# A change to a kernel

A Trainium2 kernel in raw Bass. Each change is traced through the code before it is run; then its result is given, and at the end why.

## The inputs

From the reference program:

~~~python
D_MODEL = 1024
BATCH = 1
SEQ = 1024
DEPTH = 1
DEC_BATCH = 8
DEC_SEQ = 4
PAST_LEN = 8192
PAGE_SIZE = 128
HEAD_DIM = 64
H_A = D_MODEL // 2 // HEAD_DIM
H_B = D_MODEL // 2 // HEAD_DIM
G_B = 2
R_B = H_B // G_B
H_TOTAL = H_A + H_B
D_MIX = H_TOTAL * HEAD_DIM
DILATED_PATTERNS = ((128, 1), (512, 4), (2048, 16))
A_WINDOW = 2048
BAND_BLOCK = 128
NSA_BLOCK = 64
NSA_TOPN = 16
NSA_WINDOW = 512
SEL_QCHUNK = 32
FORCE_SCORE = 1e4
N_BUCKETS = 32
BUCKET_MAX_DIST = 2048
D_FF = 2816
CONV_W = 3
EPS = 1e-6
NEG = -1e30
ATT_SCALE = HEAD_DIM ** -0.5
IN_SPLITS = (H_A * HEAD_DIM, H_A * HEAD_DIM, H_A * HEAD_DIM, H_B * HEAD_DIM) + (G_B * HEAD_DIM,) * 6 + (3 * H_B,)
N_IN = sum(IN_SPLITS)
kernel_name = 'hybrid_dilated_nsa_convffn_step'
~~~

The reference program's inputs, by name, type and shape:

~~~text
x_prompt: float32 [1, 1024, 1024]
x_sample: float32 [8, 4, 1024]
cache_a_k: float32 [1, 8, 2048, 8, 64]
cache_a_v: float32 [1, 8, 2048, 8, 64]
cache_win_k: float32 [1, 8, 512, 2, 64]
cache_win_v: float32 [1, 8, 512, 2, 64]
cache_cmp_k: float32 [1, 640, 128, 2, 64]
cache_cmp_v: float32 [1, 640, 128, 2, 64]
cache_slc_k: float32 [1, 640, 128, 2, 64]
cache_slc_v: float32 [1, 640, 128, 2, 64]
state_conv: float32 [1, 8, 2, 5632]
page_table: int32 [8, 64]
norm_attn: float32 [1, 1024]
w_in: float32 [1, 1024, 2840]
rel_bias: float32 [32, 16]
pe_cmp_k: float32 [1, 64, 64]
w_cmp_k1: float32 [1, 4096, 64]
w_cmp_k2: float32 [1, 64, 64]
pe_cmp_v: float32 [1, 64, 64]
w_cmp_v1: float32 [1, 4096, 64]
w_cmp_v2: float32 [1, 64, 64]
w_out: float32 [1, 1024, 1024]
norm_ffn: float32 [1, 1024]
w_up: float32 [1, 1024, 5632]
conv_w: float32 [1, 3, 5632]
conv_b: float32 [1, 5632]
w_down: float32 [1, 2816, 1024]
norm_final: float32 [1024]
~~~

## The kernel

This version passes the check below. Parts that the changes do not touch are left out, as marked.

~~~python
from contextlib import ExitStack
import numpy as np
import concourse.bass as bass
from concourse import mybir
F32 = mybir.dt.float32
I32 = mybir.dt.int32
ALU = mybir.AluOpType
ACT = mybir.ActivationFunctionType
AXX = mybir.AxisListType.X
P = 128
D = 1024
KC = D // P
SEQ = 1024
NB, NT = 8, 4
# ... lines 15 to 17 left out
HD = 64
HA = HB = 8
PAST = 8192
PAGE = 128
NPAGE = PAST // PAGE
POOL = NB * NPAGE * 5 // 4
# ... lines 24 to 31 left out
SLEN = 8704
# ... lines 33 to 40 left out
    def sb(self, name, shape, dt=F32):
        return self.stack.enter_context(self.nc.sbuf_tensor(f"{self.stage}_{name}", shape, dt))
    def ps(self, name, shape):
        return self.stack.enter_context(self.nc.psum_tensor(f"{self.stage}_{name}", shape, F32))
    def sem(self, name):
        handle = self.nc.alloc_semaphore(name=f"{self.stage}_{name}")
        self.sems.append(handle)
        return handle
# ... lines 49 to 59 left out
def input_projection(nc, io, scr):
    NP = 6
    W_CHUNKS = [(512, 512), (1024, 512), (2048, 512), (2560, 280), (0, 512), (1536, 512)]
    WBUF = 3
# ... lines 64 to 68 left out
    for ch in range(4):
        for t in range(NTILE):
# ... lines 71 to 73 left out
            if later and later[0][0] <= len(jobs) - 2:
                src, job = later.pop(0)
                jobs.append((*job, src))
    for ch in (4, 5):
        for c in range(4):
            for rg in range(3):
                jobs.append(("q", ch, c, rg))
                if later:
                    src, job = later.pop(0)
# ... lines 83 to 133 left out
    with ExitStack() as stack:
# ... lines 135 to 141 left out
        ident = m.sb("ident", [P, P])
# ... lines 143 to 146 left out
        ps = m.ps("ps", [P, NP, 512])
        s_x = m.sem("x_loaded")
        s_c = m.sem("consts_loaded")
# ... lines 150 to 154 left out
        s_w = [m.sem(f"w_loaded{i}") for i in range(WBUF)]
        s_pe = m.sem("job_in_psum")
        s_ev = [m.sem("job_out_by_act"), m.sem("job_out_by_dve")]
        s_st = [m.sem(f"stored{i}") for i in range(NP)]
        block = m.block()
        @block.sync
        def _(sp):
            sp.dma_start(xin[:, 0, :], io["x_prompt"][0:P, :]).then_inc(s_x, 16)
            for t in range(1, NTILE):
                src = io["x_prompt"][t * P:t * P + P, :] if t < 8 else io["x_sample"][:, :]
                sp.dma_start(xin[0:rows_of(t), t, :], src).then_inc(s_x, 16)
            sp.dma_start(ident[:, :], io["c_ident"][:, :]).then_inc(s_c, 16)
            sp.dma_start(gain[:, :], io["norm_attn"].partition_broadcast(P)).then_inc(s_c, 16)
            for ch, (c0, n) in enumerate(W_CHUNKS):
                if ch >= WBUF:
                    sp.wait_ge(s_pe, last_use[ch - WBUF] + 1)
                sp.dma_start(w[:, ch % WBUF, :, 0:n],
                             io["w_in"][:, c0:c0 + n].rearrange("(k p) n -> p k n", p=P)).then_inc(s_w[ch % WBUF], 16)
        @block.tensor
        def _(pe):
            pe.wait_ge(s_c, 32)
            for j, job in enumerate(jobs):
# ... lines 177 to 179 left out
                if job[0] == "x":
                    _, t, half = job
# ... lines 182 to 198 left out
                elif job[0] == "k":
                    _, ch, t, src = job
                    n = rows_of(t)
                    pe.wait_ge(s_ev[src % 2], src // 2 + 1)
                    cols = {0: [0, 1, 2, 3], 2: [2], 3: [0]}[ch]
# ... lines 204 to 215 left out
        def copy_out(eng, j, copy, sigmoid=None):
# ... lines 217 to 221 left out
            if job[0] == "x":
                _, t, half = job
# ... lines 224 to 238 left out
        def _(act):
            act.wait_ge(s_one, 1)
            for t in range(NTILE):
                act.wait_ge(s_x, 16 * NTILE)
                if t >= 2:
                    act.wait_ge(s_sq, t - 1)
                n = rows_of(t)
                nc.scalar.activation(sq[0:n, t % 2, :], xin[0:n, t, :], ACT.Square,
                                     accum_out=ss[0:n, t:t + 1]).then_inc(s_sq, 1)
            act.wait_ge(s_ms, 2)
            nc.scalar.activation(rstd[:, :], rms2[:, :], ACT.Sqrt).then_inc(s_rstd, 1)
            for j in range(0, NJ, 2):
                copy_out(act, j, lambda o, i, s: nc.scalar.activation(o, i, ACT.Copy, scale=s)).then_inc(s_ev[0], 1)
        @block.vector
        def _(dve):
            dve.wait_ge(s_sq, NTILE)
            dve.tensor_scalar(ms[:, :], ss[:, :], 1.0 / D, EPS, ALU.mult, ALU.add).then_inc(s_ms, 1)
            dve.wait_ge(s_ms, 1)
            dve.reciprocal(rms2[:, :], ms[:, :]).then_inc(s_ms, 1)
            dve.wait_ge(s_rstd, 1)
            dve.wait_ge(s_c, 32)
            for t in range(NTILE):
                n = rows_of(t)
                dve.scalar_tensor_tensor(out=xin[0:n, t, :], in0=xin[0:n, t, :], scalar=rstd[0:n, t:t + 1],
                                         in1=gain[0:n, :], op0=ALU.mult, op1=ALU.mult).then_inc(s_xn, 1)
            for j in range(1, NJ, 2):
                copy_out(dve, j, lambda o, i, s: dve.tensor_scalar(o, i, s, None, ALU.mult)).then_inc(s_ev[1], 1)
        @block.gpsimd
        def _(pool):
            pool.memset(ss[:, :], 1.0).then_inc(s_one, 1)
            for j, job in enumerate(jobs):
# ... lines 270 to 276 left out
                elif job[0] == "k":
                    _, ch, t, src = job
# ... lines 279 to 291 left out
def bias_tables(nc, io, scr):
# ... lines 293 to 295 left out
    H = HA + HB
    with ExitStack() as stack:
# ... lines 298 to 300 left out
        add = m.sb("add", [H, SLEN + AW + WW])
        res = m.sb("res", [H, SLEN + AW + WW])
        ps = m.ps("ps", [H, 4, CH])
        s_in = m.sem("loaded")
        s_mm = m.sem("chunk_in_psum")
        s_add = m.sem("chunk_added")
        s_out = m.sem("stored")
        block = m.block()
# ... lines 309 to 313 left out
        def _(sp):
            sp.dma_start(rel[:, :], io["rel_bias"][:, :]).then_inc(s_in, 16)
            sp.dma_start(onehot[:, :], io["c_onehot"][:, :]).then_inc(s_in, 16)
            sp.dma_start(add[:, :], io["c_masks"].partition_broadcast(H)).then_inc(s_in, 16)
            sp.wait_ge(s_add, adds[-1])
            at = 0
            for name, _, ln in tables:
                sp.dma_start(scr[name][:, :], res[:, at:at + ln]).then_inc(s_out, 16)
                at += ln
            sp.wait_ge(s_out, 16 * len(tables))
        @block.tensor
        def _(pe):
            pe.wait_ge(s_in, 48)
            for c in range(NCH):
                if c >= 4:
                    pe.wait_ge(s_add, adds[c - 4])
                pe.matmul(ps[:, c % 4, :], rel[:, :], onehot[:, c * CH:c * CH + CH],
                          start=True, stop=True).then_inc(s_mm, 1)
        @block.vector
        def _(dve):
            for c in range(NCH):
                dve.wait_ge(s_mm, c + 1)
                at = 0
                for _, o, ln in tables:
                    if o <= c * CH < o + ln:
                        x = at + c * CH - o
                        dve.tensor_tensor(res[:, x:x + CH], ps[:, c % 4, :], add[:, x:x + CH],
                                          ALU.add).then_inc(s_add, 1)
                    at += ln
def backwards(x, tiles=1):
    (part, n), (step, cols) = x.ap
    cols //= tiles
    return bass.AP(x.tensor, x.offset + step * (cols - 1), [[part, n], [step * cols, tiles], [-step, cols]])
def prompt_attention(nc, io, scr, s_moved):
# ... lines 348 to 357 left out
        it, qt = u // QT, u % QT
# ... lines 359 to 369 left out
    with ExitStack() as stack:
# ... lines 371 to 373 left out
        ident = m.sb("ident", [P, P])
# ... lines 375 to 392 left out
        psT = m.ps("psT", [P, 2, 512])
        psO = m.ps("psO", [P, 2, 512])
        s_c = m.sem("consts_loaded")
        s_gf = m.sem("gates_flipped")
        s_gs = m.sem("gates_ready")
        s_ld = [m.sem(f"pair_loaded{i}") for i in range(2)]
# ... lines 399 to 401 left out
        s_mm = m.sem("max_joined")
# ... lines 403 to 412 left out
        s_o = m.sem("unit_added")
        s_st = m.sem("mix_stored")
        block = m.block()
        @block.sync
        def _(sp):
            def load(it):
# ... lines 419 to 434 left out
                for h in range(2):
                    src = bass.AP(tab.tensor, (kd["q0"] + 2 * p + h) * width + kd["tab0"] + SEQ - back,
# ... lines 437 to 448 left out
            for it in range(1, NIT + 1):
# ... lines 450 to 455 left out
                if it <= 4 or it > 8:
                    c = it - 1 if it <= 4 else it - 5
                    sp.dma_start(scr["mixT"][c * P:c * P + P, 0:SEQ], mixT[:, c, :]).then_inc(s_st, 16)
            sp.wait_ge(s_st, 16 * KC)
        @block.tensor
        def _(pe):
            def scores(u):
                it, ki, p, qt, j0, nk = parts(u)
                i = it % 2
                for c in range(chunk0[u], chunk0[u + 1]):
# ... lines 466 to 469 left out
                    for h in range(2):
                        r = slice(h * HD, h * HD + HD)
                        pe.matmul(psS[:, c % 2, h, 0:w], qT[r, i, qt * P:qt * P + P],
                                  kT[r, i, j0 * P + k0:j0 * P + k0 + w], start=True, stop=True).then_inc(s_qk, 1)
            def transposes(u):
                nk = parts(u)[5]
                pe.wait_ge(s_ex, 2 * (u + 1))
                for b in range(bank0[u], bank0[u + 1]):
# ... lines 478 to 484 left out
                    for x in range(x0, min(x0 + 4, 2 * nk)):
                        j, h = x // 2, x % 2
                        mm = pe.transpose(psT[:, b % 2, (x - x0) * P:(x - x0) * P + P],
                                          L[:, u % 3, h, j * P:j * P + P], ident[:, :])
                    mm.then_inc(s_tr, 1)
            def values(u):
# ... lines 491 to 509 left out
                pe.transpose(psO[:, u % 2, P:2 * P], rgB[:, u % 4, :, :].rearrange("p h d -> p (h d)"),
                             ident[:, :]).then_inc(s_pv, 1)
# ... lines 512 to 514 left out
            for s in range(U + 3):
                if s < U:
                    if s % QT == 0:
                        it = s // QT
                        pe.wait_ge(s_ld[it % 2], 96 * (it // 2 + 1))
# ... lines 520 to 526 left out
        def _(pool):
            def reverse(it):
                pool.wait_ge(s_ld[it % 2], 96 * (it // 2 + 1))
# ... lines 530 to 535 left out
            for s in range(U + 4):
                if s % QT == QT - 2 and s // QT + 1 < NIT:
                    reverse(s // QT + 1)
                if s < U:
# ... lines 540 to 544 left out
                    w = rg[:, u, :].unsqueeze(2).to_broadcast([P, 2, HD])
                    if ki == 0:
                        pool.tensor_copy(rgB[:, u % 4, :, :], w).then_inc(s_rg, 1)
                    else:
                        g0 = 6 * p + kinds[ki]["gate"]
                        pool.tensor_tensor(rgB[:, u % 4, :, :], w,
                                           gsig[:, qt, g0:g0 + 4:3].unsqueeze(2).to_broadcast([P, 2, HD]),
                                           ALU.mult).then_inc(s_rg, 1)
                if s >= 4:
                    u = s - 4
                    it, ki, p, qt, j0, nk = parts(u)
                    if ki:
                        o = mixT[:, 4 + p, qt * P:qt * P + P]
                        pool.wait_ge(s_wo, u + 1)
                        pool.tensor_tensor(o, o, tmp[:, u % 4, :], ALU.add).then_inc(s_o, 1)
        @block.scalar
        def _(act):
            act.wait_ge(s_gf, 1)
            nc.scalar.activation(gsig[:, :, :], psO[:, 0, 0:QT * 24].rearrange("p (t n) -> p t n", t=QT), ACT.Sigmoid).then_inc(s_gs, 1)
            for s in range(U + 3):
# ... lines 565 to 570 left out
                if 2 <= s < U + 2:
# ... lines 572 to 575 left out
                    for b in range(bank0[u], bank0[u + 1]):
# ... lines 577 to 581 left out
                        nc.scalar.activation(PT[:, u % 3, x0:x0 + w], psT[:, b % 2, 0:w], ACT.Copy).then_inc(s_ca, 1)
                if s < U:
                    w = parts(s)[5] * P
                    act.wait_ge(s_nm, s + 1)
                    for h in range(2):
                        x = L[:, s % 3, h, 0:w]
                        nc.scalar.activation(x, x, ACT.Exp, bias=nm[:, s, h:h + 1], scale=1.0,
                                             accum_out=sm[:, s, h:h + 1]).then_inc(s_ex, 1)
                if s >= 3:
# ... lines 591 to 594 left out
                    nc.scalar.activation(Rs[:, u % 4, :], psO[:, u % 2, P:2 * P], ACT.Copy).then_inc(s_rs, 1)
        @block.vector
        def _(dve):
            n_mm = 0
            def logits(u):
# ... lines 600 to 602 left out
                if u % QT == 0:
                    dve.wait_ge(s_ld[it % 2], 96 * (it // 2 + 1))
                if u >= 3:
                    dve.wait_ge(s_tr, bank0[u - 2])
                for c in range(chunk0[u], chunk0[u + 1]):
# ... lines 608 to 610 left out
                    for h in range(2):
                        dve.tensor_tensor_reduce(L[:, u % 3, h, 512 * x:512 * x + n], psS[:, c % 2, h, 0:n],
                                                 T[:, it % 2, h, SEQ - w + 512 * x:SEQ - w + 512 * x + n], 1.0, NEG,
                                                 ALU.add, ALU.max, mx[:, u, h, x:x + 1]).then_inc(s_lg, 1)
                dve.wait_ge(s_lg, 2 * chunk0[u + 1])
                top = mx[:, u, :, 0]
                if chunk0[u + 1] - chunk0[u] == 2:
                    dve.tensor_tensor(mm2[:, u, :], mx[:, u, :, 0], mx[:, u, :, 1], ALU.max).then_inc(s_mm, 1)
                    n_mm += 1
                    dve.wait_ge(s_mm, n_mm)
# ... lines 621 to 625 left out
            def copies(u):
                nk = parts(u)[5]
                for b in range(bank0[u], bank0[u + 1]):
                    if not on_dve(b):
                        continue
                    x0 = 4 * (b - bank0[u]) * P
                    w = min(512, 2 * nk * P - x0)
                    if u >= 3:
                        dve.wait_ge(s_pv, 3 * (u - 2))
                    dve.wait_ge(s_tr, b + 1)
                    dve.tensor_copy(PT[:, u % 3, x0:x0 + w], psT[:, b % 2, 0:w]).then_inc(s_cd, 1)
            def finish(u):
                it, ki, p, qt, j0, nk = parts(u)
                dve.wait_ge(s_rs, u + 1)
                dve.wait_ge(s_pv, 3 * (u + 1))
                if ki == 0:
                    o = backwards(mixT[:, p, qt * P:qt * P + P])
                else:
                    o = backwards(tmp[:, u % 4, :])
                    if u >= 4 * QT + 4:
                        dve.wait_ge(s_o, u - 3 - 4 * QT)
                dve.tensor_tensor(o, psO[:, u % 2, 0:P], Rs[:, u % 4, :], ALU.mult).then_inc(s_wo, 1)
            dve.wait_ge(s_c, 64)
            for s in range(U + 3):
                if s < U:
                    logits(s)
                if 2 <= s < U + 2:
                    copies(s - 2)
                if 1 <= s <= U:
                    reciprocals(s - 1)
                if s >= 3:
# ... lines 657 to 839 stand in the diff
    NR = NB * NT * 2
    with ExitStack() as stack:
        m = Mem(nc, stack, "ca")
        ident = m.sb("ident", [P, P])
        flip = m.sb("flip", [P, P])
        rsum = m.sb("rsum", [P, 2, NR])
        ones = m.sb("ones", [1, P])
        kcs = m.sb("kcs", [P, NB, P])
        vcs = m.sb("vcs", [P, NB, P])
        qs = m.sb("qs", [P, 4, RS])
        biasC = m.sb("biasC", [P, NBLK])
        Ls = m.sb("Ls", [P, 2, NBLK])
        Ps = m.sb("Ps", [P, 2, NBLK])
        Pn = m.sb("Pn", [P, 2, NBLK])
        mxs = m.sb("mxs", [P, 2])
        nms = m.sb("nms", [P, 2])
        sms = m.sb("sms", [P, 2])
        rcs = m.sb("rcs", [P, 2])
        PTs = m.sb("PTs", [P, 2, P])
        score = [m.sb(f"score{i}", [NR, NBLK + 1]) for i in range(3)]
        top8 = m.sb("top8", [NR, 2, 8])
        pen = m.sb("pen", [NR, NBLK])
        penT = m.sb("penT", [P, NR])
        graw = m.sb("graw", [1, 2, RS * 24 // 2])
        qp = m.sb("qp", [P, 4, SEQ])
        kbd = m.sb("kbd", [P, 2, 32])
# ... lines 866 to 886 left out
        s_c = m.sem("loaded")
        s_z = m.sem("zeroed")
# ... lines 889 to 891 left out
        s_v = m.sem("dve")
# ... lines 893 to 901 left out
        s_o = [m.sem("prompt_out_by_dve"), m.sem("prompt_out_by_act")]
        s_st = [m.sem(f"prompt_stored{i}") for i in range(2)]
        s_out = m.sem("choice_stored")
        block = m.block()
        @block.gpsimd
        def _(pool):
            pool.memset(Qb[:, :, :, :, :], 0.0).then_inc(s_z, 1)
            pool.memset(kbd[:, :, :], 0.0).then_inc(s_z, 1)
            pool.memset(vbd[:, :], 0.0).then_inc(s_z, 1)
            pool.memset(Lp[:, :, :, :], NEG).then_inc(s_z, 1)
            pool.memset(ones[:, :], 1.0).then_inc(s_z, 1)
            pool.wait_ge(s_z, 5)
            for g in range(2):
                for half in range(2):
                    pool.dma_start(kbd[half * HD:half * HD + HD, g, half * 16:half * 16 + 16],
                                   scr["kcp"][g * HD:g * HD + HD, :]).then_inc(s_p, 16)
            for h in range(HB):
                pool.dma_start(vbd[h * 16:h * 16 + 16, h * HD:h * HD + HD], scr["vcp"][:, h // 4 * HD:h // 4 * HD + HD]).then_inc(s_p, 16)
        @block.sync
        def _(sp):
            sp.dma_start(ident[:, :], io["c_ident"][:, :]).then_inc(s_c, 16)
            sp.dma_start(flip[:, :], io["c_flip"][:, :]).then_inc(s_c, 16)
            sp.dma_start(rsum[:, :, :], io["c_rsum"].rearrange("t p n -> p t n")).then_inc(s_c, 16)
            sp.dma_start(kcs[:, :, :], scr["kcs"].rearrange("n p c -> p n c")).then_inc(s_c, 16)
            sp.dma_start(vcs[:, :, :], scr["vcs"].rearrange("n p c -> p n c")).then_inc(s_c, 16)
# ... lines 927 to 930 left out
            for r in range(4):
                for g in range(2):
                    for t in range(NT):
                        row = r * 8 + g * 4 + t
                        src = bass.AP(tab.tensor, (HA + g * 4 + r) * SLEN + 66 - t, [[0, 4], [HD, NBLK], [1, 1]])
                        sp.dma_start(biasC[row:P:32, :].unsqueeze(2), src,
                                     allow_slow_non_contiguous=True).then_inc(s_c, 16)
            sp.wait_ge(s_v, 18)
            sp.dma_start(scr["penT"][:, :], penT[:, :]).then_inc(s_out, 16)
            for n in range(QT):
                half, ch = n // 4, n % 4
                sp.wait_ge(s_o[n % 2], n // 2 + 1)
                sp.dma_start(scr["mixc"][ch * P:ch * P + P, half * 512:half * 512 + 512], outp[:, n % 2, :]).then_inc(s_st[n % 2], 16)
            sp.wait_ge(s_out, 16)
            for i in range(2):
                sp.wait_ge(s_st[i], 16 * QT // 2)
        LOADS = 16 * (7 + 4 * 2 * NT + 1 + 1 + HB + 1)
        @block.tensor
        def _(pe):
            pe.wait_ge(s_c, LOADS)
            pe.wait_ge(s_z, 5)
# ... lines 952 to 956 left out
            for b in range(NB):
                o = 32 * (b % 4)
                mm = pe.matmul(psF[o:o + 32, b // 4, 0:NBLK], Qb[:, b, :, :, :].rearrange("p r g t -> p (r g t)"),
                               kcs[:, b, :], start=True, stop=True, tile_position=(0, o))
# ... lines 961 to 970 left out
            pe.wait_ge(s_v, 10)
# ... lines 972 to 974 left out
            for t in range(2):
                mm = pe.transpose(psD[:, t * P:t * P + P], Pn[:, t, :], ident[:, :])
            mm.then_inc(s_pe, 1)
            pe.wait_ge(s_a, 4)
            pe.wait_ge(s_v, 3)
            for b in range(NB):
                mm = pe.matmul(psC[:, 0, b * 32:b * 32 + 32], vcs[:, b, :],
# ... lines 982 to 984 left out
            for qt in range(QT):
                mm = pe.transpose(psE[:, qt // 4, (qt % 4) * P:(qt % 4) * P + P],
                                  Pp[:, qt, :, :].rearrange("p h b -> p (h b)"), ident[:, :])
                if qt % 4 == 3:
                    mm.then_inc(s_pt, 1)
            pe.wait_ge(s_v, 17)
            pe.transpose(psB[:, 0:NR], pen[:, :], ident[0:NR, 0:NR]).then_inc(s_pe, 1)
            for n in range(QT):
                half, ch = n // 4, n % 4
                pe.wait_ge(s_cp, half + 1)
                if n >= 2:
                    pe.wait_ge(s_o[n % 2], n // 2)
                pe.matmul((psG, psD)[n % 2][:, :], vbd[:, ch * P:ch * P + P], PTp[:, half * 512:half * 512 + 512],
                          start=True, stop=True).then_inc(s_pv, 1)
        @block.scalar
        def _(act):
            act.dma_start(graw[:, :, :].rearrange("p a n -> p (a n)"),
                          bass.AP(scr["gates"].tensor, SEQ * 24, [[0, 1], [1, RS * 24]])).then_inc(s_c, 16)
            act.dma_start(qp[:, :, :], scr["qT"][512:1024, 0:SEQ].rearrange("(c p) n -> p c n", p=P)).then_inc(s_c, 16)
            for h in range(HB):
                src = bass.AP(scr["tabS"].tensor, (HA + h) * SLEN + 7235, [[1, P], [HD, 16], [1, 1]])
                act.dma_start(hank[:, h, :].unsqueeze(2), src, allow_slow_non_contiguous=True).then_inc(s_c, 16)
# ... lines 1007 to 1010 left out
            act.wait_ge(s_v, 7)
            for t in range(2):
                r = nc.scalar.activation(Ps[:, t, :], Ls[:, t, :], ACT.Exp, bias=nms[:, t:t + 1], scale=1.0,
# ... lines 1014 to 1018 left out
            nc.scalar.activation(PTs[:, :, :], psD[:, 0:2 * P].rearrange("p (a n) -> p a n", a=2), ACT.Copy).then_inc(s_a, 1)
            for half in range(2):
                act.wait_ge(s_pt, half + 1)
                nc.scalar.activation(PTp[:, half * 512:half * 512 + 512], psE[:, half, :], ACT.Copy).then_inc(s_cp, 1)
            for n in range(1, QT, 2):
                act.wait_ge(s_pv, n + 1)
                if n >= 2:
                    act.wait_ge(s_st[1], 16 * (n // 2))
                nc.scalar.activation(outp[:, 1, :], psD[:, :], ACT.Copy).then_inc(s_o[1], 1)
        @block.vector
        def _(dve):
            dve.wait_ge(s_c, LOADS)
            dve.wait_ge(s_z, 5)
            for g in range(2):
                h = slice(g * HD, g * HD + HD)
# ... lines 1034 to 1103 left out
def sample_dilated(nc, io, scr):
    NTL = 8
    FAR = (LA - 512) // 512
    with ExitStack() as stack:
        m = Mem(nc, stack, "sa")
        ident = m.sb("ident", [P, P])
# ... lines 1110 to 1116 left out
        KT = m.sb("KT", [P, 2, 4, P])
# ... lines 1118 to 1125 left out
        psT = m.ps("psT", [P, 2, 512])
# ... lines 1127 to 1129 left out
        s_free = m.sem("buffer_free")
        s_z = m.sem("zeroed")
        s_c = m.sem("consts_loaded")
# ... lines 1133 to 1135 left out
        s_ld = [m.sem(f"sequence_loaded{a}") for a in range(2)]
# ... lines 1137 to 1148 left out
        s_o = m.sem("sequence_out")
        s_st = m.sem("stored")
        block = m.block()
        PER = 2 * (FAR + 2)
        @block.sync
        def _(sp):
# ... lines 1155 to 1164 left out
            with sp.Fori(0, NB // 2) as i:
                for a in range(2):
                    b = i * 2 + a
                    sp.wait_ge(s_pv, i * 2)
                    for X, name, new in ((K, "cache_a_k", "s_ak"), (V, "cache_a_v", "s_av")):
                        cache = io[name]
                        for tl in range(FAR):
                            src = cache[bass.ds(b, 1), 512 * tl:512 * tl + 512, :].rearrange(
# ... lines 1173 to 1185 left out
        def _(pool):
            for a in range(2):
                pool.memset(K[a][:, NTL - 1, :], 0.0).then_inc(s_z, 1)
                pool.memset(V[a][:, NTL - 1, :], 0.0).then_inc(s_z, 1)
            pool.memset(Qa[:, :, :, :, :], 0.0).then_inc(s_z, 1)
            pool.memset(ones[:, :], 1.0).then_inc(s_z, 1)
            with pool.Fori(0, NB // 2) as i:
                for a in range(2):
                    pool.wait_ge(s_mx, i * 2 + a + 1)
                    pool.wait_ge(s_sub, i * 2)
                    pool.sem_inc(s_free, 1)
                    nc.gpsimd.partition_all_reduce(M[:, a, :], mx[:, a, :], P, bass.bass_isa.ReduceOp.max).then_inc(s_M, 1)
# ... lines 1198 to 1296 left out
def sample_selected(nc, io, scr, mixB, GB, Qb, idx):
    NQ = 4
    TQ = HD // NQ
    NTL = HD + 1 + LW // P + 1
    NSEL = HD + 1
    NC = 2 * NQ
    with ExitStack() as stack:
        m = Mem(nc, stack, "sb")
        ident = m.sb("ident", [P, P])
        ones = m.sb("ones", [P, P])
        cur = m.sb("cur", [P, 2, NQ], I32)
# ... lines 1308 to 1313 left out
        raw = m.sb("raw", [P, NC, TQ, P])
        ext = m.sb("ext", [P, 2, 2, NTL - HD, P])
        KT = m.sb("KT", [P, 2, 4, P])
        L = m.sb("L", [P, NTL, 32])
        PB = m.sb("PB", [P, NTL, 32])
# ... lines 1319 to 1324 left out
        psT = m.ps("psT", [P, 3, 512])
# ... lines 1326 to 1329 left out
        s_free = m.sem("buffer_free")
        s_z = m.sem("zeroed")
        s_c = m.sem("consts_loaded")
        s_bt = m.sem("bias_transposed")
        s_bc = m.sem("bias_copied")
        s_cur = [m.sem(f"turns_indices_ready_{kv}") for kv in "kv"]
        s_ld = [m.sem(f"chunk_loaded{c}") for c in range(NC)]
# ... lines 1337 to 1349 left out
        s_o = m.sem("sequence_out")
        s_st = m.sem("stored")
        block = m.block()
        caches = [io[n].rearrange("(n x) p c -> n (x p c)", x=1).rearrange("n (q e) -> (n q) e", q=2 * NQ)
# ... lines 1354 to 1420 left out
        def _(pe):
# ... lines 1422 to 1429 left out
            def turn(b, i, a):
# ... lines 1431 to 1551 left out
        ident = m.sb("ident", [P, P])
# ... lines 1553 to 1564 left out
        ps = m.ps("ps", [P, 6, 512])
        psC = m.ps("psC", [P, 2, 512])
        s_c = m.sem("consts_loaded")
        s_one = m.sem("padding_set")
        s_w = m.sem("weights_loaded")
# ... lines 1570 to 1579 left out
        s_ev = [m.sem("half_copied_by_act"), m.sem("half_copied_by_dve")]
        s_st = m.sem("x1_stored")
        block = m.block()
# ... lines 1583 to 1632 left out
        def copies(eng, which, copy):
            for t in range(NTILE):
                n = rows_of(t)
                j = 2 * t + which
                eng.wait_ge(s_tr, j + 1)
                copy(hT[:, which * 4:which * 4 + 4, t * P:t * P + n],
                     ps[:, j % 6, :].rearrange("p (k n) -> p k n", k=4)[:, :, 0:n]).then_inc(s_ev[which], 1)
        @block.scalar
        def _(act):
            act.wait_ge(s_one, 1)
            for t in range(NTILE):
                n = rows_of(t)
                act.wait_ge(s_x1, 2 * t + 2)
                if t >= 1:
                    act.wait_ge(s_sq, t)
                nc.scalar.activation(sq[0:n, :], x1[0:n, t, :], ACT.Square, accum_out=ss[0:n, t:t + 1]).then_inc(s_sq, 1)
            act.wait_ge(s_ms, 2)
            nc.scalar.activation(rstd[:, :], rms2[:, :], ACT.Sqrt).then_inc(s_rstd, 1)
            copies(act, 0, lambda o, i: nc.scalar.activation(o, i, ACT.Copy))
# ... lines 1652 to 1676 left out
        def _(pool):
            pool.memset(ss[:, :], 1.0).then_inc(s_one, 1)
def up_projection(nc, io, scr, hT, convT, G, cs, s_moved):
    WBUF = 4
# ... lines 1681 to 1688 left out
        ps = m.ps("ps", [P, 6, 512])
        s_w = [m.sem(f"weights_loaded{i}") for i in range(2)]
        s_pe = m.sem("group_in_psum")
        s_z = m.sem("edges_set")
# ... lines 1693 to 1695 left out
        s_g = m.sem("gated")
        s_cs = m.sem("state_kept")
        block = m.block()
        wup = io["w_up"].rearrange("(k p) (v n) -> p v k n", p=P, v=2)
        @block.sync
        def _(sp):
            with sp.Fori(0, NFF // 2) as i:
                for a in range(2):
                    sp.wait_ge(s_pe, i * 12)
                    for v in range(2):
                        sp.dma_start(w[a][:, v, :, :], wup[:, v, :, bass.ds(i * 2 * P + a * P, P)]).then_inc(s_w[a], 16)
        @block.tensor
        def _(pe):
            with pe.Fori(0, NFF // 2) as i:
                for a in range(2):
                    pe.wait_ge(s_w[a], (i + 1) * 32)
                    for v in range(2):
                        for g, (r0, n) in enumerate(RG):
                            b = v * 3 + g
                            pe.wait_ge(s_u, i * 12 + a * 6 + b - 5 if a else i * 12)
                            for k in range(KC):
                                mm = pe.matmul(ps[:, b, 0:n], w[a][:, v, k, :], hT[:, k, r0:r0 + n],
                                               start=(k == 0), stop=(k == KC - 1))
                            mm.then_inc(s_pe, 1)
        @block.gpsimd
        def _(pool):
            pool.memset(U[:, :, :, 0:2], 0.0).then_inc(s_z, 1)
            with pool.Fori(0, NFF // 2) as i:
                for a in range(2):
                    j = i * 2 + a
                    pool.wait_ge(s_u, i * 12 + a * 6 + 6)
                    for v in range(2):
                        u = j + v * NFF
                        pool.tensor_copy(cs[:, bass.ds(u, 1), 0:2], U[:, a:a + 1, v, SEQ:SEQ + 2])
                        pool.tensor_copy(cs[:, bass.ds(u, 1), 2:2 + 2 * NB].rearrange("p u (b t) -> p (u b) t", t=2),
                                         S[:, a, v, :, NT:NT + 2]).then_inc(s_cs, 1)
# ... lines 1732 to 1786 left out
        ident = m.sb("ident", [P, P])
# ... lines 1788 to 1797 left out
        ps = m.ps("ps", [P, 4, 512])
        psC = m.ps("psC", [NS, 2, 512])
        s_c = m.sem("consts_loaded")
        s_w = [m.sem(f"weights_loaded{i}") for i in range(2)]
# ... lines 1802 to 1811 left out
        s_st = [m.sem(f"y_stored{i}") for i in range(2)]
        block = m.block()
# ... lines 1814 to 1839 left out
        def _(pool):
            for c in range(NTC):
                pool.wait_ge(s_tk, c + 1)
                pool.dma_start(io["new_conv_p"][:, c * 512:c * 512 + 512], tail[0:2, c % 2, :]).then_inc(s_ts[c % 2], 16)
                pool.dma_start(io["new_conv_s"][:, c * 512:c * 512 + 512], tail[2:NS, c % 2, :]).then_inc(s_ts[c % 2], 16)
            for i in range(2):
                pool.wait_ge(s_ts[i], 32 * len(range(i, NTC, 2)))
# ... lines 1847 to 1909 left out
        idx = m.sb("idx", [P, 4, NB], I32)
# ... lines 1911 to 1947 left out
    odd = (np.arange(P)[:, None] % 2) * 4 + np.arange(4)[None, :]
# ... lines 1949 to 1991 left out
    arrays, io = {}, {}
    for name, a in given.items():
        arrays[f"in_{name}"] = np.ascontiguousarray(a)
        io[name] = nc.dram_tensor(f"in_{name}", a.shape, mybir.dt.from_np(a.dtype), kind="ExternalInput").ap()
    for name, (shape, _) in OUTPUTS.items():
        io[name] = nc.dram_tensor(f"out_{name}", shape, F32, kind="ExternalOutput").ap()
    scr = {name: nc.dram_tensor(f"scr_{name}", shape, F32, kind="Internal").ap() for name, shape in SCRATCH.items()}
# ... lines 1999 to 2001 left out
~~~

## The check

Each version is built for the chip and then run in the instruction-level simulator with its race detector on. The run must end, and the outputs must be finite and agree with the reference within bounds. A version can fail by a data race, a semaphore race, a deadlock, NaN or inf, wrong values, a read of memory that it has not written, or a refusal by the build. The simulator fills memory that was never written with NaN and refuses most reads of bytes that still belong to an earlier tile. The race detector takes semaphore waits and drains, with what follows from them, as order. Queue order serves between TensorE's matmuls and transposes, except in the row-tile case below; on another engine it does not order a compute instruction's write after an earlier compute instruction's read, whatever the distance. It also counts as data races, when nothing orders them, two engines on one PSUM bank and 32-partition quadrant, reads included; two matmuls from different row tiles of one tiling mode into one bank and quadrant; and two Pool instructions in which different Q7 cores both read or both write the same 16 partitions, the cores being counted from each operand's start partition. A wait on an engine's compute instruction covers its earlier compute instructions. Most reads of SBUF or PSUM bytes last written under another tensor's name are refused, padding included.

## Change 1, to the kernel above

~~~diff
--- before.py
+++ after.py
@@ -657,183 +657,226 @@
                     finish(s - 3)
 def compress(nc, io, scr, idx):
     NQ = 4
-    TQ = HD // NQ
-    PB = SEQ // HD
+    PB = SEQ // PAGE
+    NE = PB + 1
+    NPG = NPAGE + NE
+    NG = 2 * NB
+    LAG = 5
+    RING = 6
+    W = 2 * NPG
     with ExitStack() as stack:
         m = Mem(nc, stack, "cmp")
-        ident = m.sb("ident", [P, P])
         ptr = m.sb("ptr", [P, NB], I32)
         odd = m.sb("odd", [P, NQ], I32)
         idx4 = m.sb("idx4", [P, NB], I32)
-        cur = m.sb("cur", [P, NQ], I32)
-        w1 = m.sb("w1", [P, 2, HD, P])
-        w2 = m.sb("w2", [P, 2, P])
-        raw = m.sb("raw", [P, 2 * NQ, TQ, P])
-        KT = m.sb("KT", [P, 2, TQ, P])
+        table = m.sb("table", [1, NB * NPAGE], I32)
+        ident = m.sb("ident", [P, P])
+        fold = m.sb("fold", [P, HD])
+        w1 = m.sb("w1", [P, 2, HD, HD])
+        w2 = m.sb("w2", [P, 2, HD])
+        X = m.sb("X", [P, 2, 2, NPG, P])
+        half = m.sb("half", [P, 2, 2, W])
+        z = m.sb("z", [P, RING, W])
+        hid = m.sb("hid", [P, RING, W])
         bias = m.sb("bias", [P, 2])
-        hid = m.sb("hid", [P, 2, P])
-        kv_out = m.sb("kv_out", [P, 2, P])
-        psT = m.ps("psT", [P, 4, 512])
-        psH = m.ps("psH", [P, 2, 512])
-        psK = m.ps("psK", [P, 2, P])
-        s_free = m.sem("buffer_free")
-        s_z = m.sem("zeroed")
+        ko = m.sb("ko", [P, 2, P])
+        kp = m.sb("kp", [P, 2 * PB])
+        vo = m.sb("vo", [P, 2, P])
+        vp = m.sb("vp", [P, P])
+        psH = m.ps("psH", [P, 2, 2, 512])
+        psZ = m.ps("psZ", [P, 512])
+        psK = m.ps("psK", [P, 2, 512])
         s_c = m.sem("consts_loaded")
+        s_t = m.sem("page_table_loaded")
         s_i = m.sem("indices_ready")
-        s_cur = m.sem("turns_indices_ready")
         s_w = m.sem("weights_loaded")
         s_pp = m.sem("prompt_blocks_loaded")
-        s_ld = [m.sem(f"chunk_loaded{c}") for c in range(2 * NQ)]
-        s_tb = m.sem("bank_transposed")
-        s_ev = [m.sem("bank_copied_by_act"), m.sem("bank_copied_by_dve")]
-        s_mm = m.sem("chunk_multiplied")
+        s_f = m.sem("fold_ready")
+        s_k = [m.sem(f"key_pages_loaded{i}") for i in range(2)]
+        s_v = [m.sem(f"value_pages_loaded{i}") for i in range(2)]
+        s_mm = m.sem("group_multiplied")
+        s_h = m.sem("halves_copied")
+        s_s = m.sem("halves_summed")
+        s_z = m.sem("sum_copied")
         s_b = m.sem("bias_copied")
         s_g = m.sem("gelu_done")
         s_2 = m.sem("compressed_in_psum")
         s_o = m.sem("compressed_copied")
-        s_st = m.sem("compressed_stored")
+        s_sk = [m.sem(f"keys_stored{i}") for i in range(2)]
+        s_sv = [m.sem(f"values_stored{i}") for i in range(2)]
+        s_sp = m.sem("prompt_compressed_stored")
         block = m.block()
-        caches = [io[n].rearrange("(n x) p c -> n (x p c)", x=1).rearrange("n (q e) -> (n q) e", q=2 * NQ)
-                  for n in ("cache_cmp_k", "cache_cmp_v")]
-        NC = 2 * NQ
+        def pages(queue, kv, b, s_pages):
+            cache = io[("cache_cmp_k", "cache_cmp_v")[kv]]
+            for n in range(NPAGE):
+                at = b * NPAGE + n
+                page = nc.values_load(table[0:1, at:at + 1], engines=[queue.engine], min_val=0, max_val=POOL - 1)
+                queue.dma_start(X[:, kv, b % 2, n, :],
+                                cache[bass.ds(page, 1), :, :].rearrange("n p c -> (n p) c")).then_inc(s_pages[b % 2], 16)
         @block.sync
         def _(sp):
-            sp.dma_start(ident[:, :], io["c_ident"][:, :]).then_inc(s_c, 16)
-            sp.dma_start(odd[:, :], io["c_odd"][:, :]).then_inc(s_c, 16)
+            sp.dma_start(table[:, :], io["page_table"][:, :]).then_inc(s_t, 16)
+            for kv, n in enumerate("kv"):
+                for h in range(2):
+                    sp.dma_start(w1[h * HD:h * HD + HD, kv, :, :],
+                                 io[f"w_cmp_{n}1"].rearrange("(t d) o -> t d o", d=HD)).then_inc(s_w, 16)
+                    sp.dma_start(w2[h * HD:h * HD + HD, kv, :], io[f"w_cmp_{n}2"][:, :]).then_inc(s_w, 16)
+                    for g in range(2):
+                        sp.dma_start(X[h * HD:h * HD + HD, kv, 0, NPG - 1, g * HD:g * HD + HD],
+                                     io[f"pe_cmp_{n}"][:, :]).then_inc(s_pp, 16)
+                sp.dma_start(X[:, kv, 0, NPAGE:NPG - 1, :],
+                             io[f"new_cmp_{n}_p"].rearrange("(n p) c -> p n c", p=P)).then_inc(s_pp, 16)
+            sp.wait_ge(s_t, 16)
+            for b in range(NB):
+                if b >= 2:
+                    sp.wait_ge(s_mm, 4 * (2 * (b - 2) + 1))
+                pages(sp, 0, b, s_k)
+        @block.gpsimd
+        def _(pool):
+            pool.dma_start(ident[:, :], io["c_ident"][:, :]).then_inc(s_c, 16)
+            pool.dma_start(odd[:, :], io["c_odd"][:, :]).then_inc(s_c, 16)
             for b in range(NB):
                 src = bass.AP(io["page_table"].tensor, b * NPAGE, [[1, NPAGE], [0, 2], [1, 1]])
-                sp.dma_start(ptr[:, b:b + 1], src, allow_slow_non_contiguous=True).then_inc(s_c, 16)
-            for kv, n in enumerate("kv"):
-                new = io[f"new_cmp_{n}_p"].rearrange("(b t) c -> b t c", t=HD)
-                for q in range(NQ):
-                    c = kv * NQ + q
-                    sp.dma_start(raw[0:PB, c, :, :], new[:, q * TQ:q * TQ + TQ, :]).then_inc(s_pp, 16)
-                    for g in range(2):
-                        sp.dma_start(raw[PB:PB + 1, c, :, g * HD:g * HD + HD],
-                                     io[f"pe_cmp_{n}"][q * TQ:q * TQ + TQ, :].unsqueeze(0)).then_inc(s_pp, 16)
-            sp.wait_ge(s_z, 2)
-            for kv, n in enumerate("kv"):
-                for g in range(2):
-                    r = slice(g * HD, g * HD + HD)
-                    sp.dma_start(w1[r, kv, :, r], io[f"w_cmp_{n}1"].rearrange("(t d) o -> d t o", d=HD)).then_inc(s_w, 16)
-                    sp.dma_start(w2[r, kv, r], io[f"w_cmp_{n}2"][:, :]).then_inc(s_w, 16)
-            sp.wait_ge(s_o, 2)
-            sp.dma_start(scr["kcp"][:, :], kv_out[:, 0, 0:PB]).then_inc(s_st, 16)
-            sp.dma_start(scr["vcp"][:, :], kv_out[0:PB, 1, :]).then_inc(s_st, 16)
-            with sp.Fori(0, NB) as b:
-                sp.wait_ge(s_o, b * 2 + 4)
-                sp.dma_start(scr["kcs"][bass.ds(b, 1), :, :].rearrange("n p c -> p n c"),
-                             kv_out[:, 0:1, :]).then_inc(s_st, 16)
-                sp.dma_start(scr["vcs"][bass.ds(b, 1), :, :].rearrange("n p c -> p n c"),
-                             kv_out[:, 1:2, :]).then_inc(s_st, 16)
-            sp.wait_ge(s_st, 32 * (NB + 1))
-        @block.gpsimd
-        def _(pool):
-            pool.memset(w1[:, :, :, :], 0.0).then_inc(s_z, 1)
-            pool.memset(w2[:, :, :], 0.0).then_inc(s_z, 1)
-            pool.wait_ge(s_i, 2)
-            with pool.Fori(0, NB) as b:
-                for c in range(NC):
-                    pool.wait_ge(s_ld[c], b * 16)
-                pool.tensor_copy(cur[:, :], idx[:, :, bass.ds(b, 1)].rearrange("p q n -> p (q n)")).then_inc(s_cur, 1)
-                pool.wait_ge(s_cur, b + 1)
-                for c in range(NC):
-                    pool.wait_ge(s_tb, (b * NC + c + 1) * 4)
-                    pool.sem_inc(s_free, 1)
-                    pool.indirect_dma_start(
-                        raw[:, c, :, :].rearrange("p t c -> p (t c)"), None, caches[c // NQ],
-                        bass.IndirectOffsetOnAxis(ap=cur[:, c % NQ:c % NQ + 1], axis=0)).then_inc(s_ld[c], 16)
+                pool.dma_start(ptr[:, b:b + 1], src, allow_slow_non_contiguous=True).then_inc(s_c, 16)
+            for n in range(NG):
+                b, kv = n // 2, n % 2
+                pool.wait_ge(s_o, n + 1)
+                if kv == 0:
+                    pool.dma_start(scr["kcs"][b, :, :], ko[:, b % 2, :]).then_inc(s_sk[b % 2], 16)
+                    if b == 0:
+                        pool.dma_start(scr["kcp"][:, :], kp[:, :]).then_inc(s_sp, 16)
+                else:
+                    to = scr["vcs"][b, :, :].rearrange("(n r) c -> r n c", r=2)
+                    for r in range(2):
+                        pool.dma_start(to[r, :, :], vo[r * HD:r * HD + HD, b % 2, :]).then_inc(s_sv[b % 2], 16)
+                    if b == 0:
+                        to = scr["vcp"].rearrange("(n r) c -> r n c", r=2)
+                        for r in range(2):
+                            pool.dma_start(to[r, :, :], vp[r * HD:r * HD + PB, :]).then_inc(s_sp, 16)
+            for i in range(2):
+                pool.wait_ge(s_sk[i], 16 * NB // 2)
+                pool.wait_ge(s_sv[i], 32 * NB // 2)
+            pool.wait_ge(s_sp, 48)
         @block.tensor
         def _(pe):
-            pe.wait_ge(s_c, 16 * (2 + NB))
-            pe.wait_ge(s_pp, 16 * 3 * NC)
-            def transposes(turn, c, n):
-                for j in range(4):
-                    if not (isinstance(turn, int) and turn == 0 and c == 0):
-                        pe.wait_ge(s_ev[j % 2], (turn * NC + c) * 2 - 1 + j // 2)
-                    for t in range(TQ // 4):
-                        mm = pe.transpose(psT[:, j, t * P:t * P + n], raw[0:n, c, j * (TQ // 4) + t, :], ident[0:n, 0:n])
-                    mm.then_inc(s_tb, 1)
-            def multiply(turn, c, n):
-                kv, q = c // NQ, c % NQ
-                if q == 0:
-                    if not (isinstance(turn, int) and turn == 0):
-                        pe.wait_ge(s_g, turn * 2 + kv - 1)
-                pe.wait_ge(s_ev[0], (turn * NC + c + 1) * 2)
-                pe.wait_ge(s_ev[1], (turn * NC + c + 1) * 2)
-                for t in range(TQ):
-                    mm = pe.matmul(psH[:, kv, 0:n], w1[:, kv, q * TQ + t, :], KT[:, c % 2, t, 0:n],
-                                   start=(q == 0 and t == 0), stop=(q == NQ - 1 and t == TQ - 1))
-                mm.then_inc(s_mm, 1)
-            def second(turn, kv, n):
-                pe.wait_ge(s_g, turn * 2 + kv + 1)
-                pe.wait_ge(s_o, turn * 2 + kv)
-                if kv == 0:
-                    pe.matmul(psK[:, 0, 0:n], w2[:, 0, :], hid[:, 0, 0:n], start=True, stop=True).then_inc(s_2, 1)
-                else:
-                    pe.matmul(psK[0:n, 1, :], hid[:, 1, 0:n], w2[:, 1, :], start=True, stop=True).then_inc(s_2, 1)
-            def turn_of(turn, n, n2):
-                for c in range(NC + 1):
-                    if c < NC:
-                        if n == P:
-                            pe.wait_ge(s_ld[c], 16 * turn)
-                        transposes(turn, c, n)
-                    if c >= 1:
-                        if n < P and c == 1:
-                            pe.wait_ge(s_w, 16 * 8)
-                        multiply(turn, c - 1, n)
-                    if c == NQ + 1:
-                        second(turn, 0, n2)
-                second(turn, 1, n2)
-            turn_of(0, PB + 1, PB)
-            with pe.Fori(1, NB + 1) as turn:
-                turn_of(turn, P, P)
-        def copies(eng, turn, n, which, copy):
-            for c in range(NC):
-                for j in (which, which + 2):
-                    eng.wait_ge(s_tb, (turn * NC + c) * 4 + j + 1)
-                    if c >= 2 or not (isinstance(turn, int) and turn == 0):
-                        eng.wait_ge(s_mm, turn * NC + c - 1)
-                    copy(KT[:, c % 2, j * 4:j * 4 + 4, 0:n],
-                         psT[:, j, :].rearrange("p (t n) -> p t n", t=4)[:, :, 0:n]).then_inc(s_ev[which], 1)
-                if c == NQ + 1:
-                    yield 0
-            yield 1
+            def multiply(n):
+                b, kv = n // 2, n % 2
+                cols = W if b == 0 else 2 * NPAGE
+                pe.wait_ge((s_k, s_v)[kv][b % 2], 16 * NPAGE * (b // 2 + 1))
+                if n >= 2:
+                    pe.wait_ge(s_h, 2 * (n - 1))
+                for i in range(HD // 2):
+                    for r in range(2):
+                        rows = slice(r * HD, r * HD + HD)
+                        for c in range(2):
+                            x = X[rows, kv, b % 2, :, :].rearrange("p n (g d) -> p (n g) d", g=2)[:, 0:cols, 2 * i + c]
+                            mm = pe.matmul(psH[c * HD:c * HD + HD, n % 2, r, 0:cols], w1[rows, kv, 2 * i + c, :], x,
+                                           start=(i == 0), stop=(i == HD // 2 - 1))
+                            if i == HD // 2 - 1:
+                                mm.then_inc(s_mm, 1)
+            def add_halves(n):
+                cols = W if n < 2 else 2 * NPAGE
+                pe.wait_ge(s_h, 2 * (n + 1))
+                if n >= 1:
+                    pe.wait_ge(s_z, n)
+                for r in range(2):
+                    pe.matmul(psZ[r * HD:r * HD + HD, 0:cols], fold[:, :], half[:, n % 2, r, 0:cols],
+                              start=True, stop=True).then_inc(s_s, 1)
+            def second(n):
+                b, kv = n // 2, n % 2
+                np_ = NPAGE + PB if b == 0 else NPAGE
+                pe.wait_ge(s_g, n + 1)
+                if n >= 1:
+                    pe.wait_ge(s_o, n)
+                for r in range(2):
+                    rows = slice(r * HD, r * HD + HD)
+                    for g in range(2):
+                        if kv == 0:
+                            mm = pe.matmul(psK[g * HD:g * HD + HD, r, 0:np_], w2[rows, 0, :],
+                                           hid[rows, n % RING, g:2 * np_:2], start=True, stop=True)
+                        else:
+                            mm = pe.matmul(psK[r * HD:r * HD + HD, r, g * HD:g * HD + HD],
+                                           hid[rows, n % RING, g:2 * NPAGE:2], w2[rows, 1, :], start=True, stop=True)
+                        if kv == 0 or b > 0:
+                            mm.then_inc(s_2, 1)
+                        else:
+                            pe.matmul(psK[r * HD:r * HD + PB, r, P + g * HD:P + g * HD + HD],
+                                      hid[rows, n % RING, 2 * NPAGE + g:2 * (NPAGE + PB):2], w2[rows, 1, :],
+                                      start=True, stop=True).then_inc(s_2, 1)
+            pe.wait_ge(s_w, 16 * 8)
+            pe.wait_ge(s_pp, 16 * 10)
+            for n in range(NG + LAG):
+                if n < NG:
+                    multiply(n)
+                if n == 1:
+                    pe.wait_ge(s_f, 1)
+                if 1 <= n <= NG:
+                    add_halves(n - 1)
+                if n >= LAG:
+                    second(n - LAG)
         @block.scalar
         def _(act):
-            def turn_of(turn, n, n2):
-                for kv in copies(act, turn, n, 0, lambda o, i: nc.scalar.activation(o, i, ACT.Copy)):
-                    act.wait_ge(s_mm, turn * NC + NQ * (kv + 1))
-                    if n < P:
+            act.wait_ge(s_t, 16)
+            for b in range(2):
+                pages(act, 1, b, s_v)
+            for b in range(NB):
+                if b + 2 < NB:
+                    act.wait_ge(s_mm, 4 * (2 * b + 2))
+                    pages(act, 1, b + 2, s_v)
+                for kv in range(2):
+                    n = 2 * b + kv
+                    cols = 2 * (NPAGE + PB) if b == 0 else 2 * NPAGE
+                    act.wait_ge(s_z, n + 1)
+                    if b == 0:
                         act.wait_ge(s_b, kv + 1)
-                    act.wait_ge(s_2, turn * 2 + kv - 1 if kv else turn * 2)
-                    nc.scalar.activation(hid[:, kv, 0:n2], psH[:, kv, 0:n2], ACT.Gelu_apprx_tanh,
+                    if n >= RING:
+                        act.wait_ge(s_2, 4 * (n - RING + 1))
+                    nc.scalar.activation(hid[:, n % RING, 0:cols], z[:, n % RING, 0:cols], ACT.Gelu_apprx_tanh,
                                          bias=bias[:, kv:kv + 1], scale=1.0).then_inc(s_g, 1)
-            turn_of(0, PB + 1, PB)
-            with act.Fori(1, NB + 1) as turn:
-                turn_of(turn, P, P)
         @block.vector
         def _(dve):
             dve.wait_ge(s_c, 16 * (2 + NB))
+            dve.tensor_reduce(fold[:, :], ident[:, :].rearrange("p (j n) -> p n j", j=2), AXX, ALU.add).then_inc(s_f, 1)
             dve.tensor_scalar(idx4[:, :], ptr[:, :], 2 * NQ, None, ALU.mult).then_inc(s_i, 1)
             dve.wait_ge(s_i, 1)
             for q in range(NQ):
-                r = dve.tensor_tensor(idx[:, q, :], idx4[:, :], odd[:, q:q + 1].to_broadcast([P, NB]), ALU.add)
-            r.then_inc(s_i, 1)
-            def turn_of(turn, n, n2):
-                for kv in copies(dve, turn, n, 1, lambda o, i: dve.tensor_copy(o, i)):
-                    if n < P:
-                        dve.wait_ge(s_mm, NQ * (kv + 1))
-                        dve.tensor_copy(bias[:, kv:kv + 1], psH[:, kv, PB:PB + 1]).then_inc(s_b, 1)
-                    dve.wait_ge(s_2, turn * 2 + kv + 1)
-                    dve.wait_ge(s_st, turn * 32)
-                    if n < P and kv == 1:
-                        dve.tensor_copy(kv_out[0:n2, kv, :], psK[0:n2, kv, :]).then_inc(s_o, 1)
-                    else:
-                        dve.tensor_copy(kv_out[:, kv, 0:n2], psK[:, kv, 0:n2]).then_inc(s_o, 1)
-            turn_of(0, PB + 1, PB)
-            with dve.Fori(1, NB + 1) as turn:
-                turn_of(turn, P, P)
+                dve.tensor_tensor(idx[:, q, :], idx4[:, :], odd[:, q:q + 1].to_broadcast([P, NB]), ALU.add).then_inc(s_i, 1)
+            def copy_out(n):
+                b, kv = n // 2, n % 2
+                dve.wait_ge(s_2, 4 * (n + 1))
+                if b >= 2:
+                    dve.wait_ge((s_sk, s_sv)[kv][b % 2], 16 * (kv + 1) * (b // 2))
+                if kv == 0:
+                    if b == 0:
+                        for r in range(2):
+                            dve.tensor_copy(kp[:, r:2 * PB:2], psK[:, r, NPAGE:NPAGE + PB])
+                    dve.tensor_copy(ko[:, b % 2, 0:P:2], psK[:, 0, 0:NPAGE])
+                    dve.tensor_copy(ko[:, b % 2, 1:P:2], psK[:, 1, 0:NPAGE]).then_inc(s_o, 1)
+                else:
+                    if b == 0:
+                        for r in range(2):
+                            dve.tensor_copy(vp[r * HD:r * HD + PB, :], psK[r * HD:r * HD + PB, r, P:2 * P])
+                    dve.tensor_copy(vo[0:HD, b % 2, :], psK[0:HD, 0, 0:P])
+                    dve.tensor_copy(vo[HD:P, b % 2, :], psK[HD:P, 1, 0:P]).then_inc(s_o, 1)
+            for n in range(NG + LAG):
+                if n < NG:
+                    cols = W if n < 2 else 2 * NPAGE
+                    dve.wait_ge(s_mm, 4 * (n + 1))
+                    if n >= 2:
+                        dve.wait_ge(s_s, 2 * (n - 1))
+                    for r in range(2):
+                        dve.tensor_copy(half[:, n % 2, r, 0:cols], psH[:, n % 2, r, 0:cols]).then_inc(s_h, 1)
+                if 1 <= n <= NG:
+                    x = n - 1
+                    cols = W if x < 2 else 2 * NPAGE
+                    dve.wait_ge(s_s, 2 * (x + 1))
+                    if x >= RING:
+                        dve.wait_ge(s_g, x - RING + 1)
+                    if x < 2:
+                        dve.tensor_copy(bias[:, x:x + 1], psZ[:, W - 2:W - 1]).then_inc(s_b, 1)
+                    dve.tensor_copy(z[:, x % RING, 0:cols], psZ[:, 0:cols]).then_inc(s_z, 1)
+                if n >= LAG:
+                    copy_out(n - LAG)
 def compressed_attention(nc, io, scr, mixB, GB, Qb):
     QT = SEQ // P
     NBLK = PAST // HD
~~~

### Trace

**Step 1. The hunk.** One hunk rewrites `compress`.
- Constants: `PB = 8`, `NE = 9`, `NPG = 73`, `NG = 16`, `LAG = 5`, `RING = 6`, `W = 146`.
- SBUF: `raw`, `KT`, `cur` and `kv_out` go. `table`, `fold`, `X`, `half`, `z`, `ko`, `kp`, `vo`, `vp` come. `w1`, `w2` and `hid` change shape.
- PSUM: `psH` 4 banks, `psZ` 1, `psK` 2.
- Semaphores: `s_t`, `s_f`, `s_k`, `s_v`, `s_h`, `s_s`, `s_z` (new meaning), `s_sk`, `s_sv`, `s_sp`. `s_free`, `s_cur`, `s_ld`, `s_tb`, `s_ev` and `s_st` go.
- SP loads weights and key pages, ACT loads value pages and runs gelu, Pool loads constants and stores, PE multiplies, DVE copies.

**Step 2. Space.** `X` is 2·2·73·128·4 = 149504 bytes per partition and `w1` is 32768. `table` takes 2048, `half` 2336, `z` and `hid` 3504 each, `ko` and `vo` 1024 each, `w2`, `ident` and `vp` 512 each, `fold` 256, and the rest 152. The sum is 197656. The Trainium skill's SBUF page gives about 208 KiB usable, so about 15200 bytes remain. `idx` adds 128. Other outer tensors are in left-out lines. PSUM uses 7 of 8 banks.

**Step 3. Is the new product right?** `w1` has token t on partitions, then d, then o. `multiply` takes `w1[rows, kv, 2 * i + c, :]`, [64,64], and columns (page, g) at d = 2i+c. The merge `(n g)` is legal because 128 = 2·64. Even d lands in partitions 0:64 and odd d in 64:128. `fold[p, n]` sums `ident` over j, so it is 1 where p mod 64 = n, and `add_halves` adds the two parts. Each block half r lands in `psZ[r*HD...]`. The pe row sits on both partition halves of page 72, so column 144 = `W - 2` is the bias for both r. The arithmetic matches the old block-diagonal form.

**Step 4. Row tiles and accumulation flags.** Could two row tiles share a bank? Row tile r writes `psH[..., n % 2, r, ...]`, bank r only. The two c groups open together sit in different quadrants, so one's `start` does not clear the other's bits. In `second`, row tile r writes `psK[..., r, ...]` for keys, values and the prompt part alike. Several `start=True` products share a bank there, but none accumulates later. `add_halves` uses all 128 rows. No row-tile conflict arises. Outputs at partition 64 carry no `tile_position`; whether the builder derives it is not shown.

**Step 5. Load counts.** `s_w`: 2·2·2 = 8 DMAs, wait 128. `s_pp`: 2·(4+1) = 10, wait 160. `s_c`: 2+8, wait 160. `s_t`: 16, awaited by both SP and ACT before their register reads. Page loads: 64 per sequence, and the wait is 1024·(b//2+1), always the full outstanding total. For b=2 SP waits `s_mm` ≥ 4, so multiply(0) is done with buffer 0. ACT waits 8 before value pages 2, so multiply(1) is done. For b=7 the waits are 44 and 48, after multiply(10) and multiply(11). Both protect the reads of `X`, and no semaphore mixes two generations.

**Step 6. Does anything read unwritten `X`?** Buffer 0 at b=0 reads 146 columns: 64 cache pages, 8 prompt pages and the pe page, all loaded. Buffer 1 reads only 128 columns, pages 0 to 63. `half` and `z` use `W` for n<2, the same cutoff as b==0. Gelu reads 144 columns, and `second` reads at most 144. Every one of those is written first.

**Step 7. PSUM hand-offs.** multiply(2) waits `s_h` ≥ 2, both copies of n=0; multiply(15) waits 28, both copies of n=13. add_halves(1) waits `s_z` ≥ 1, and the bias read precedes that z copy on DVE, so the wait covers it. `half` for n=2 is rewritten after `s_s` ≥ 2, when add_halves(0) is done. second(n) waits `s_o` ≥ n, whose increment follows every psK read. PE and DVE never meet on a bank.

**Step 8. Rings.** z(6) goes over z(0) after `s_g` ≥ 1. Gelu 6 goes over hid(0) after `s_2` ≥ 4. Does `s_2` rise by 4 each time? Keys: four. Values with b>0: four. Values at b=0: the main product does not increment and the prompt one does, four again. z(15) waits `s_g` ≥ 10 and gelu(15) waits `s_2` ≥ 40, second(9).

**Step 9. Is there a wait cycle?** ACT holds gelu(0) until `s_mm` ≥ 8. PE reaches multiply(1) without a drain wait, since n<2. At b=1 ACT waits 16, multiply(3), which needs `s_h` ≥ 4 and value pages 1, already issued. PE's first `second` comes at trip 5, needing gelu(0), which only needed multiply(1) and z(0). At b=4 ACT waits 40, multiply(9). Before it PE runs second(3), needing `s_g` ≥ 4; ACT has done 8. DVE before half(9) needs z(7), `s_g` ≥ 2, and copy_out(3). At b=6 and 7 ACT has no page wait. The tail, trips 16 to 20, runs second(11) to second(15). No cycle closes, because the lag leaves gelu ahead.

**Step 10. Stores.** copy_out for b=2 waits `s_sk[0]` ≥ 16 or `s_sv[0]` ≥ 32, equal to the b=0 stores. The final waits are 64, 128 and 48; the issued counts are 4·16, 4·32 and 16+32. `ko` interleaves blocks 2n+r. `vo` keeps r in partition halves and the view `(n r) c -> r n c` restores the order. `kp` is [128,16] and `vp` is stored as 8 rows for each r. This agrees with the old page order, p//2 and p%2.

**Step 11. Same-engine DVE hazards.** `idx4` is read after `s_i` ≥ 1. `s_i` now ends at 5, but its only wait is at 1 and Pool's wait at 2 is gone. Rewrites of `half`, `z`, `ko` and `vo` each follow a wait that came through another engine's completion. The left-out Mem and block code decides the end-of-stage ordering for `idx`.

**Step 12. Legality.** Copies from PSUM are on DVE with fp32 outputs, Pool touches no PSUM, and stores are plain. `table[:, :]` is 1×512 from `page_table`. If that is 8×64 the shapes differ, though the kernel already sends [64,2,1] to `ptr[:, b:b+1]`. The 512 `values_load` calls per queue could strain registers; how the builder recycles them is not shown. The argument order of `tensor_reduce` is likewise undecided by printed lines.

**Step 13. Weighing.** No ordering, count, value or coverage fault was found. The riskiest new access is the page load over `X[:, kv, b % 2, n, :]`, closed by `sp.wait_ge(s_mm, 4 * (2 * (b - 2) + 1))` and ACT's `4 * (2 * b + 2)`. The remaining risk is a build refusal over registers, tile position or outer SBUF tensors. The forecast is a pass.

Verdict before the run: it passes the check (chance of passing: 77 in 100).

### Result

The version passed the check. It also gave the right result on a Trainium2 chip.

## Why change 1 passed

A near version failed with a semaphore race:

~~~text
SemaphoreRace: DVE (I-19403) waits for semaphore $119 cmp_compressed_stored0 >= 16, which can be met by Pool (I-9291) (incremented it to 16) and also by Pool (I-9299) (incremented it to 32): on hardware the wait may pass after either.
~~~

From that version to this one:

~~~diff
--- before.py
+++ after.py
@@ -703,5 +703,6 @@
         s_2 = m.sem("compressed_in_psum")
         s_o = m.sem("compressed_copied")
-        s_st = [m.sem(f"compressed_stored{i}") for i in range(2)]
+        s_sk = [m.sem(f"keys_stored{i}") for i in range(2)]
+        s_sv = [m.sem(f"values_stored{i}") for i in range(2)]
         s_sp = m.sem("prompt_compressed_stored")
         block = m.block()
@@ -742,5 +743,5 @@
                 pool.wait_ge(s_o, n + 1)
                 if kv == 0:
-                    pool.dma_start(scr["kcs"][b, :, :], ko[:, b % 2, :]).then_inc(s_st[0], 16)
+                    pool.dma_start(scr["kcs"][b, :, :], ko[:, b % 2, :]).then_inc(s_sk[b % 2], 16)
                     if b == 0:
                         pool.dma_start(scr["kcp"][:, :], kp[:, :]).then_inc(s_sp, 16)
@@ -748,11 +749,12 @@
                     to = scr["vcs"][b, :, :].rearrange("(n r) c -> r n c", r=2)
                     for r in range(2):
-                        pool.dma_start(to[r, :, :], vo[r * HD:r * HD + HD, b % 2, :]).then_inc(s_st[1], 16)
+                        pool.dma_start(to[r, :, :], vo[r * HD:r * HD + HD, b % 2, :]).then_inc(s_sv[b % 2], 16)
                     if b == 0:
                         to = scr["vcp"].rearrange("(n r) c -> r n c", r=2)
                         for r in range(2):
                             pool.dma_start(to[r, :, :], vp[r * HD:r * HD + PB, :]).then_inc(s_sp, 16)
-            pool.wait_ge(s_st[0], 16 * NB)
-            pool.wait_ge(s_st[1], 32 * NB)
+            for i in range(2):
+                pool.wait_ge(s_sk[i], 16 * NB // 2)
+                pool.wait_ge(s_sv[i], 32 * NB // 2)
             pool.wait_ge(s_sp, 48)
         @block.tensor
@@ -844,5 +846,5 @@
                 dve.wait_ge(s_2, 4 * (n + 1))
                 if b >= 2:
-                    dve.wait_ge(s_st[kv], 16 * (kv + 1) * (b - 1))
+                    dve.wait_ge((s_sk, s_sv)[kv][b % 2], 16 * (kv + 1) * (b // 2))
                 if kv == 0:
                     if b == 0:
~~~

The easiest place to break is the reuse of `ko` and `vo` from b = 2 on. DVE must know that the store of sequence b-2 has landed, while the store of b-1 may still be in flight. The line that keeps this right is `dve.wait_ge((s_sk, s_sv)[kv][b % 2], 16 * (kv + 1) * (b // 2))`, with one semaphore per slot and kind.

At b = 2, `s_sk[0]` has had only the b = 0 store. The b = 2 store follows `pool.wait_ge(s_o, n + 1)`, so it cannot be issued until DVE has refilled the slot. The value 16 therefore has one source.

The near version put every key store on `s_st[0]` and waited for `16 * (kv + 1) * (b - 1)`, which is 16 at b = 2. By then the b = 1 store could also be in flight, and nothing here orders the completions of these two DMAs. The message says exactly this: `compressed_stored0 >= 16` can be met by Pool I-9291 or I-9299, the first two increments of that semaphore, so the key stores of b = 0 and b = 1. The DMA page of the Trainium skill states the same danger for two DMAs in flight on one semaphore: increments of the later one can fill the count. The rule comes from the message and that page.

The trace in hindsight. The forecast was right. Steps 5 and 10 decided it: each load or store wait is tied to its own slot's semaphore. Step 10's counts recount correctly: 16 and 32 at b = 2, then 64, 128 and 48 at the end. It did not say why the b = 1 store cannot meet the wait; `[b % 2]` is the reason.

Step 9 also recounts: at b = 4 the code waits `4 * (2 * b + 2)`, which is 40 and is met by multiply(9), and PE runs second(3) in trip 8, before multiply(9) in trip 9.

The pass settles step 12's doubts over registers, shapes and `tensor_reduce`, and step 4's over tile position. Steps 2 and 11 leaned on left-out lines.

To carry over. When DMA stores from a two-slot buffer guard its reuse, check that every increment of each wait's semaphore which the wait does not count is ordered after the wait or after the increments it counts, as one semaphore per slot gives here, so that a later store in flight cannot supply the awaited value.
